# Transformer trunk block: dilated-window attention, causal convolution, gating and layer norm

A Trainium2 kernel in Tile, and a series of changes to it. Each change is traced through the code, then its result is given.

Weights and activations are split into high and low parts, and the tensor engine forms most projections from three products per block, chunk by chunk, in three `mm` PSUM tiles. Twelve units of four head pairs by three dilations run scores, exponentials, transposes and values in a two-deep pipe, and `combine` merges the three dilations of a head pair. A sample phase then streams cached keys and values through a few rotating slots while convolutions and gates run, and the tail normalises the convolution, applies `w_b`, `w_a` and `w_out`, and ends in a layer norm. Most of the large SBUF tiles live in single-buffered tags `S0` to `S23` and `X0` to `X15`, so a new tile obtains a slot only after every access to the earlier tile there. The framework derives that order and the semaphores from tile accesses, with manual edges such as `after_load` added on top.

## The kernel

This version passes the check below.

~~~python
from contextlib import ExitStack
import numpy as np
import concourse.bass as bass
from concourse import mybir
from concourse._compat import with_exitstack
F32 = mybir.dt.float32
F32R = mybir.dt.float32r
AF = mybir.ActivationFunctionType
ALU = mybir.AluOpType
AX = mybir.AxisListType
PSUM = bass.MemoryType.PSUM
DRAM = bass.MemoryType.DRAM
P = 128
D = 1024
KT = D // P
NP_ = 1024
NS = 64
NT = NP_ + NS
CHUNKS = ((0, 384), (384, 352), (736, 352))
GROUPS = ((128, 1), (512, 4), (2048, 16))
ALPHA = 2.0 ** 0.25
EPS = 1e-5
NEG = -1e30
F_AVAL, F_AGATE, F_ZA, F_Q, F_K, F_V, F_ZB, F_GA, F_GB = 0, 8, 16, 24, 36, 48, 60, 64, 72
TCKW = {"schedule_with_timeline_sim": True}
HP = 1500
LP = -800
BURSTS = (((0, 1), (2, 3), (4, 5), (6, 7)), ((0, 1, 2, 3), (4, 5), (6, 7)), ((0, 1, 2, 3), (4, 5, 6, 7)))
SYNC = mybir.DependencyInfo(mybir.DependencyClass.Sync, mybir.DependencyReason.DATA)
V_SLOTS = (14, 15, 16, 17, 19, 21, 22, 23)
B_CONV = (2, 4, 6, 8, 11)
W_CONV = ((5,), (6,), (7,), ())
@with_exitstack
def trunk_kernel(ctx, tc, I, O):
    nc = tc.nc
    sync, act, dve, pool, pe = nc.sync, nc.scalar, nc.vector, nc.gpsimd, nc.tensor
    const = ctx.enter_context(tc.tile_pool(name="const", bufs=1))
    xs = ctx.enter_context(tc.tile_pool(name="xs", bufs=1))
    wp = ctx.enter_context(tc.tile_pool(name="wp", bufs=2))
    sp = ctx.enter_context(tc.tile_pool(name="sp", bufs=1))
    hp = ctx.enter_context(tc.tile_pool(name="hp", bufs=1))
    tiny = ctx.enter_context(tc.tile_pool(name="tiny", bufs=2))
    psm = ctx.enter_context(tc.tile_pool(name="psm", bufs=1, space=PSUM))
    dram = ctx.enter_context(tc.tile_pool(name="dram", bufs=1, space=DRAM))
    uid = [0]
    def nm(s):
        uid[0] += 1
        return f"{s}_{uid[0]}"
    def slot(i, shape, dt=F32, n="s"):
        return sp.tile(shape, dt, tag=f"S{i}", name=nm(n))
    def xslot(i, shape, dt=F32R, n="x"):
        return xs.tile(shape, dt, tag=f"X{i}", name=nm(n))
    def half(tag, shape, bufs, dt=F32):
        return hp.tile(shape, dt, tag=tag, bufs=bufs, name=nm(tag))
    def mm_ps():
        return psm.tile([P, 512], F32, tag="mm", bufs=3, name=nm("mm"))
    def s_ps():
        return psm.tile([P, 2, 512], F32, tag="S", bufs=1, name=nm("S"))
    def pt_ps():
        return psm.tile([P, 512], F32, tag="PT", bufs=2, name=nm("PT"))
    def o_ps():
        return psm.tile([P, 512], F32, tag="O", bufs=1, name=nm("O"))
    raw_first = wp.tile([P, D], F32, tag="raw", name=nm("raw"))
    xraw = [slot(8 + k, [P, NT], n="xraw") for k in range(KT)]
    for q in range(4):
        w = slice(q * 256, (q + 1) * 256)
        sync.dma_start(out=raw_first[:, w], in_=I["w_in"][F_Q][:, w])
        for k in (2 * q, 2 * q + 1):
            sync.dma_start(out=xraw[k][:, :CHUNKS[0][1]], in_=I["xT"][:, k, :CHUNKS[0][1]])
    raw_second = wp.tile([P, D], F32, tag="raw", name=nm("raw"))
    sync.dma_start(out=raw_second, in_=I["w_in"][F_K])
    for c0, cn in CHUNKS[1:]:
        for k in range(KT):
            sync.dma_start(out=xraw[k][:, c0:c0 + cn], in_=I["xT"][:, k, c0:c0 + cn])
    xhi = [xslot(k, [P, NT]) for k in range(KT)]
    xlo = [xslot(8 + k, [P, NT]) for k in range(KT)]
    def split(dst_hi, dst_lo, src):
        h = act.activation(out=dst_hi, in_=src, func=AF.Copy)
        dve.tensor_tensor(out=dst_lo, in0=src, in1=dst_hi.bitcast(F32), op=ALU.subtract)
        return h
    def cload(name, shape):
        t = const.tile(shape, F32, name=nm(name))
        sync.dma_start(out=t, in_=I[name])
        return t
    def load_w(src, n, raw=None, parts=1):
        if raw is None:
            raw = wp.tile([P, D], F32, tag="raw", name=nm("raw"))
            sync.dma_start(out=raw[:, :n], in_=src)
        hi = wp.tile([P, D], F32R, tag="hi", name=nm("hi"))
        lo = wp.tile([P, D], F32R, tag="lo", name=nm("lo"))
        with tc.high_priority(HP):
            for i in range(0, n, n // parts):
                s = split(hi[:, i:i + n // parts], lo[:, i:i + n // parts], raw[:, i:i + n // parts])
            pace(s)
        return hi, lo
    copies = []
    for g, step in ((2, 255), (1, 252), (0, 120)):
        W = GROUPS[g][0]
        for b in range(8):
            for r in range(0, W - 8, step):
                copies.append((O[f"nb{g}"][b, r:r + step], I[f"cache{g}"][b, r + 8:r + 8 + step]))
    credit = [0.0, 0.0]
    def pace(ins):
        credit[0] += credit[1]
        while credit[0] >= 1.0 and copies:
            credit[0] -= 1.0
            dst, src = copies.pop(0)
            with tc.issue_after(ins.ins):
                act.dma_start(out=dst, in_=src)
    w0 = load_w(None, D, raw_first, parts=4)
    for ci, (c0, cn) in enumerate(CHUNKS):
        if ci == 1:
            w1 = load_w(None, D, raw_second)
        for k in range(KT):
            split(xhi[k][:, c0:c0 + cn], xlo[k][:, c0:c0 + cn], xraw[k][:, c0:c0 + cn])
    b_sb = cload("b_in", [P, 80])
    ident = cload("ident", [P, P])
    sel = cload("sel", [P, 32])
    hmask = cload("hmask", [P, 8])
    convw = cload("conv_w", [P, 8, 31])
    convb = cload("conv_b", [P, 8])
    clg = cload("conv_ln_g", [P, 8])
    clb = cload("conv_ln_b", [P, 8])
    ones = const.tile([P, P], F32, name="ones")
    pool.memset(ones, 1.0 / D)
    eps = const.tile([P, 1], F32, name="eps")
    pool.memset(eps, EPS)
    bq8 = const.tile([P, 12], F32, name="bq8")
    dve.tensor_scalar(out=bq8, in0=b_sb[:, F_Q:F_Q + 12], scalar1=0.125, scalar2=None, op0=ALU.mult)
    def proj_chunk(parts, c0, cn):
        ps = mm_ps()
        ops = []
        for hi, lo, xh, xl in parts:
            for k in range(len(xh)):
                w = slice(k * P, (k + 1) * P)
                x = slice(c0, c0 + cn)
                ops += [(hi[:, w], xh[k][:, x]), (hi[:, w], xl[k][:, x]), (lo[:, w], xh[k][:, x])]
        for i, (a, b) in enumerate(ops):
            pe.matmul(ps[:, :cn], a, b, start=(i == 0), stop=(i == len(ops) - 1))
        return ps[:, :cn]
    def proj(parts, evac):
        for ci, (c0, cn) in enumerate(CHUNKS):
            evac(ci, c0, cn, proj_chunk(parts, c0, cn))
    def in_proj(f, evac, w=None):
        hi, lo = w or load_w(I["w_in"][f], D)
        proj([(hi, lo, xhi, xlo)], evac)
    def to_tile(dst, f, d, q=False):
        bias = bq8[:, f - F_Q:f - F_Q + 1] if q else b_sb[:, f:f + 1]
        def ev(ci, c0, cn, ps):
            n = min(cn, NP_ - c0)
            parts = [(dst[:, :NP_].rearrange("p (r i) -> p r i", r=d)[:, :, c0 // d:(c0 + n) // d],
                      ps[:, :n].rearrange("p (i r) -> p r i", r=d))]
            if d == 1:
                parts = [(dst[:, c0:c0 + cn], ps)]
            elif n < cn:
                parts.append((dst[:, NP_:], ps[:, n:]))
            for o, i in parts:
                act.activation(out=o, in_=i, func=AF.Identity, bias=bias, scale=0.125 if q else 1.0)
        return ev
    attn = [None] * 4
    keep = [slot(18, [P, NT], n="keep"), None, slot(20, [P, NT], n="keep")]
    qs = keep[0][:, :12 * NS].rearrange("p (g n) -> p g n", g=12)
    vn = [keep[2][:96, 512 * w:512 * w + 512] for w in range(2)]
    usv = []
    qkv_i = [0]
    rot = {}
    def rotate(key, slots):
        i = rot.get(key, 0)
        rot[key] = i + 1
        return slots[i % len(slots)]
    def qtiles(g):
        out = []
        for t in range(8):
            if g == 0:
                q = slice(t * P, (t + 1) * P)
                k = slice(max(t - 1, 0) * P, (t + 1) * P)
                out.append((q, k, 2 if t else 1, [t - 1, t] if t else [t]))
            elif g == 1:
                n, r = divmod(t, 4)
                q = slice(256 * r + P * n, 256 * r + P * (n + 1))
                k = slice(256 * r, 256 * r + P * (n + 1))
                out.append((q, k, 1 + n, [r, 4 + r] if n else [r]))
            else:
                q = slice(t * P, (t + 1) * P)
                out.append((q, q, 1, [t]))
        return out
    vd = dram.tile([3, NP_, 512], F32, name="vd")
    XP = None
    def project_v(g):
        nonlocal XP
        if XP is None:
            XP = slot(10, [P, KT, 2, NS], F32R, n="xp")
            for k in range(KT):
                pool.tensor_copy(out=XP[:, k, 0], in_=xhi[k][:, NP_:])
                pool.tensor_copy(out=XP[:, k, 1], in_=xlo[k][:, NP_:])
        wh, wl = [], []
        for i in range(4):
            raw = wp.tile([P, D], F32, tag="raw", name=nm("raw"))
            sync.dma_start(out=raw, in_=I["w_v"][g, :, i * D:(i + 1) * D])
            hi = slot(V_SLOTS[2 * i], [P, 2, 512], F32R, n="vhi")
            lo = slot(V_SLOTS[2 * i + 1], [P, 2, 512], F32R, n="vlo")
            with tc.high_priority(HP):
                s = split(hi.rearrange("p a b -> p (a b)"), lo.rearrange("p a b -> p (a b)"), raw)
                pace(s)
            wh += [hi[:, j] for j in range(2)]
            wl += [lo[:, j] for j in range(2)]
        vb = slot(11, [P, 512], n="vb")
        sync.dma_start(out=vb, in_=I["b_v"][g:g + 1].to_broadcast([P, 512]))
        n0 = NP_ - min(GROUPS[g][0], NP_)
        for t in range(9):
            ps = mm_ps()
            st = slot(rotate("vst", (12, 13)), [P, 512], n="vst")
            if t < 8:
                c = slice(t * P, (t + 1) * P)
                ops = []
                for k in range(KT):
                    ops += [(xhi[k][:, c], wh[k]), (xhi[k][:, c], wl[k]), (xlo[k][:, c], wh[k])]
                for i, (a, b) in enumerate(ops):
                    pe.matmul(ps, a, b, start=(i == 0), stop=(i == len(ops) - 1))
                dve.tensor_tensor(out=st, in0=ps, in1=vb, op=ALU.add)
                pool.dma_start(out=vd[g, c], in_=st)
                if t * P >= n0:
                    pool.dma_start(out=O[f"vt{g}"][t * P - n0:(t + 1) * P - n0], in_=st)
            else:
                ops = [(XP[:, k].rearrange("p a n -> p (a n)"), w[k]) for k in range(KT) for w in (wh, wl)]
                for i, (a, b) in enumerate(ops):
                    pe.matmul(ps, a, b, start=(i == 0), stop=(i == len(ops) - 1))
                act.activation(out=st[:NS], in_=ps[NS:], func=AF.Copy)
                dve.tensor_tensor(out=st[:NS], in0=ps[:NS], in1=st[:NS], op=ALU.add)
                dve.tensor_tensor(out=st[:NS], in0=st[:NS], in1=vb[:NS], op=ALU.add)
                for w in range(2):
                    pool.tensor_copy(out=vn[w][32 * g:32 * g + 32], in_=st[32 * w:32 * w + 32])
                pool.dma_start(out=O[f"vt{g}"][NP_ - n0:], in_=st[:NS])
    def load_v(f, g):
        vt = slot(rotate("vt", (6, 7)), [P, 8, P], n="vt")
        src = vd[g, :, f * P:(f + 1) * P]
        if g == 0:
            sync.dma_start(out=vt, in_=src.rearrange("(t p) x -> p t x", p=P))
        elif g == 1:
            for n in range(2):
                sync.dma_start(out=vt[:, 4 * n:4 * n + 4],
                               in_=src[512 * n:512 * n + 512].rearrange("(i r) x -> i r x", r=4))
        else:
            d = src.rearrange("(i t b) x -> b i t x", t=8, b=2)
            for b in range(2):
                sync.dma_start(out=vt[64 * b:64 * b + 64], in_=d[b])
        return vt
    pipe = []
    def visit(burst=None):
        with tc.high_priority(700):
            gate = pipe[-1]["exp"] if pipe else None
            if pipe and "pts" not in pipe[-1]:
                transposes(pipe[-1])
            if len(pipe) == 2 or burst is None:
                values(pipe.pop(0), gate)
            if burst:
                scores(burst, gate)
                pipe.append(burst)
    def together(m, gate):
        tc.add_manual_dep(m.ins, gate.ins.name, SYNC, reason="the row starts complete")
    def scores(x, gate):
        un = x["unit"]
        g, q, k, st, tiles = un["g"], un["q"], un["k"], un["st"], un["tiles"]
        off, n = {}, 0
        for t in x["tiles"]:
            off[t] = n
            n += tiles[t][2] * P
        ps = s_ps()
        for t in x["tiles"]:
            qc, kc, nb, _ = tiles[t]
            for h in range(2):
                hs = slice(64 * h, 64 * h + 64)
                m = pe.matmul(ps[:, h, off[t]:off[t] + nb * P], q[hs, qc], k[hs, kc], start=True, stop=True)
                if gate is not None:
                    together(m, gate)
                    gate = None
        pr = half("P", [P, 2, 512], 2)
        for t in x["tiles"]:
            nk = tiles[t][2] * P
            b0 = 0 if g == 2 else 256 - nk
            c = slice(off[t], off[t] + nk)
            for h in range(2):
                dve.tensor_tensor_reduce(out=pr[:, h, c], in0=ps[:, h, c], in1=un["bias"][:, h, b0:b0 + nk],
                                         scale=-1.0, scalar=3e38, op0=ALU.add, op1=ALU.min,
                                         accum_out=st[:, t, h, 0:1])
        blocks = []
        for t in x["tiles"]:
            c = slice(off[t], off[t] + tiles[t][2] * P)
            for h in range(2):
                x["exp"] = act.activation(out=pr[:, h, c], in_=pr[:, h, c], func=AF.Exp, scale=-1.0,
                                          bias=st[:, t, h, 0:1], accum_out=st[:, t, h, 1:2])
                blocks += [(t, h, j, off[t] + j * P) for j in range(tiles[t][2])]
        x["pr"], x["blocks"] = pr, blocks
    def transposes(x):
        blocks = x["blocks"]
        pts = half("PT", [P, 8, P], 2)
        for i0 in range(0, len(blocks), 4):
            part = blocks[i0:i0 + 4]
            pp = pt_ps()
            for i, (t, h, j, c) in enumerate(part):
                m = pe.transpose(pp[:, i * P:(i + 1) * P], x["pr"][:, h, c:c + P], ident)
                if i0 + i == 0:
                    together(m, x["exp"])
            src = pp[:, :len(part) * P]
            dst = pts[:, i0:i0 + len(part)].rearrange("p a b -> p (a b)")
            if i0:
                x["evac"] = act.activation(out=dst, in_=src, func=AF.Copy)
            else:
                dve.tensor_copy(out=dst, in_=src)
        x["pts"] = pts
    def values(x, gate):
        un = x["unit"]
        g, og, vt = un["g"], un["og"], un["vt"]
        place = {b[:3]: i for i, b in enumerate(x["blocks"])}
        first = True
        for t in x["tiles"]:
            _, _, nb, vb = un["tiles"][t]
            if t % 4 == 0:
                un["po"] = o_ps()
            po = un["po"]
            oc = slice((t % 4) * P, (t % 4 + 1) * P)
            for j in range(nb):
                for h in range(2):
                    m = pe.matmul(po[64 * h:64 * h + 64, oc], vt[:, vb[j], 64 * h:64 * h + 64],
                                  x["pts"][:, place[t, h, j]], start=(j == 0), stop=(j == nb - 1))
                    if first:
                        together(m, x["evac"])
                        if gate is not None and gate is not x["exp"]:
                            together(m, gate)
                        first = False
            if t % 4 == 3:
                t4 = t // 4
                if g == 0:
                    dst, src = og[:, 512 * t4:512 * (t4 + 1)], po
                elif g == 1:
                    dst = og[:, 512 * t4:512 * (t4 + 1)].rearrange("p (i r) -> p r i", r=4)
                    src = po.rearrange("p (r i) -> p r i", r=4)
                else:
                    dst = og.rearrange("p (i c) -> p c i", c=16)[:, 8 * t4:8 * t4 + 8]
                    src = po.rearrange("p (c i) -> p c i", c=8)
                if t4:
                    act.activation(out=dst, in_=src, func=AF.Copy)
                else:
                    dve.tensor_copy(out=dst, in_=src)
        if t == 7 and g:
            s2 = un["st"].rearrange("p t h x -> p t (h x)")
            scr = un["scr"]
            if g == 1:
                d = scr.rearrange("(n i r) x -> i n (r x)", n=2, r=4)
                pool.dma_start(out=d, in_=s2.rearrange("p (n r) x -> p n (r x)", n=2))
            else:
                d = scr.rearrange("(i t b) x -> b i t x", t=8, b=2)
                for b in range(2):
                    pool.dma_start(out=d[b], in_=s2[64 * b:64 * b + 64])
    def prompt_attention(f, g, q, k, vt, scr):
        bias = half("bias", [P, 2, 256], 1)
        sync.dma_start(out=bias, in_=I["pbias"][g, f])
        st = tiny.tile([P, 8, 2, 2], F32, tag="st", bufs=4, name=nm("st"))
        og = slot(rotate("O", (8, 9, 10, 11)), [P, NP_], n="og")
        un = {"g": g, "q": q, "k": k, "vt": vt, "scr": scr, "bias": bias, "st": st, "og": og, "tiles": qtiles(g)}
        for b in BURSTS[g]:
            visit({"unit": un, "tiles": b})
        return og, st if g == 0 else scr
    def combine(f, res):
        stn = tiny.tile([P, 3, 8, 4], F32, tag="stn", bufs=1, name=nm("stn"))
        dve.tensor_copy(out=stn[:, 0].rearrange("p t x -> p (t x)"), in_=res[0][1].rearrange("p t h x -> p (t h x)"))
        for g in (1, 2):
            pool.dma_start(out=stn[:, g], in_=res[g][1].rearrange("(t p) x -> p t x", p=P))
        nmax = stn.rearrange("p g t (h x) -> p g t h x", x=2)[:, :, :, :, 0]
        lsum = stn.rearrange("p g t (h x) -> p g t h x", x=2)[:, :, :, :, 1]
        mn = tiny.tile([P, 8, 2], F32, tag="mn", name=nm("mn"))
        e = tiny.tile([P, 3, 8, 2], F32, tag="e", bufs=1, name=nm("e"))
        el = tiny.tile([P, 3, 8, 2], F32, tag="el", bufs=1, name=nm("el"))
        den = tiny.tile([P, 8, 2], F32, tag="den", name=nm("den"))
        w = tiny.tile([P, 3, 2, 8], F32, tag="w", name=nm("w"))
        dve.tensor_tensor(out=mn, in0=nmax[:, 0], in1=nmax[:, 1], op=ALU.min)
        dve.tensor_tensor(out=mn, in0=mn, in1=nmax[:, 2], op=ALU.min)
        for g in range(3):
            dve.tensor_tensor(out=e[:, g], in0=mn, in1=nmax[:, g], op=ALU.subtract)
        ef = e.rearrange("p g t h -> p (g t h)")
        act.activation(out=ef, in_=ef, func=AF.Exp)
        for g in range(3):
            dve.tensor_tensor(out=el[:, g], in0=e[:, g], in1=lsum[:, g], op=ALU.mult)
        dve.tensor_tensor(out=den, in0=el[:, 0], in1=el[:, 1], op=ALU.add)
        dve.tensor_tensor(out=den, in0=den, in1=el[:, 2], op=ALU.add)
        dve.reciprocal(out=den, in_=den)
        for g in range(3):
            dve.tensor_tensor(out=w[:, g].rearrange("p h t -> p t h"), in0=e[:, g], in1=den, op=ALU.mult)
        pw = pt_ps()
        pe.transpose(pw[:48, :P], w.rearrange("p g h t -> p (g h t)"), ident)
        wt = half("PT", [48, P], 2)
        act.activation(out=wt, in_=pw[:48, :P], func=AF.Copy)
        wd = dram.tile([3, 2, NP_], F32, name=nm("wd"))
        pool.dma_start(out=wd.rearrange("g h (t p) -> (g h t) p", p=P), in_=wt)
        at = attn[f]
        for g in range(3):
            wb = slot(rotate("W", (12, 13)), [P, NP_], n="wb")
            for h in range(2):
                pool.dma_start(out=wb[64 * h:64 * h + 64, :], in_=wd[g, h:h + 1, :].to_broadcast([64, NP_]))
            if g == 0:
                dve.tensor_tensor(out=at[:, :NP_], in0=res[g][0], in1=wb, op=ALU.mult)
            else:
                dve.tensor_tensor(out=wb, in0=res[g][0], in1=wb, op=ALU.mult)
                dve.tensor_tensor(out=at[:, :NP_], in0=at[:, :NP_], in1=wb, op=ALU.add)
    PAD = 30
    cvd = dram.tile([8, P, NT], F32, name="cvd")
    def conv_inputs(c):
        ub = slot(21 + c % 2, [P, PAD + NP_], n="ub")
        us = usv[c % 3]
        pool.memset(ub[:, :PAD], 0.0)
        sync.dma_start(out=us[:, :, :PAD], in_=I["state_conv"][c])
        wg = load_w(I["w_in"][F_AGATE + c], D)
        wv = load_w(I["w_in"][F_AVAL + c], D)
        b = b_sb[:, F_AVAL + c:F_AVAL + c + 1]
        bg = b_sb[:, F_AGATE + c:F_AGATE + c + 1]
        def spans(c0, cn):
            n = min(cn, NP_ - c0)
            out = [(slice(0, n), ub[:, PAD + c0:PAD + c0 + n], lambda a: a)]
            if n < cn:
                out.append((slice(n, cn), us[:, :, PAD:], lambda a: a.rearrange("p (b t) -> p b t", b=8)))
            return out
        for c0, cn in CHUNKS:
            ps = proj_chunk([(*wg, xhi, xlo)], c0, cn)
            for sl, dst, view in spans(c0, cn):
                act.activation(out=dst, in_=view(ps[:, sl]), func=AF.Sigmoid, bias=bg)
        for c0, cn in CHUNKS:
            ps = proj_chunk([(*wv, xhi, xlo)], c0, cn)
            for sl, dst, view in spans(c0, cn):
                dve.scalar_tensor_tensor(out=dst, in0=view(ps[:, sl]), scalar=b, in1=dst, op0=ALU.add, op1=ALU.mult)
        pool.dma_start(out=O["convp"][c], in_=ub[:, NP_:])
        pool.dma_start(out=O["convs"][c], in_=us[:, :, 8:])
        return ub, us
    def conv(c, ub, us):
        acc = slot(23, [P, NT], n="cv")
        accs = acc[:, NP_:].rearrange("p (b t) -> p b t", b=8)
        for j in range(31):
            w = convw[:, c, j:j + 1]
            if j == 0:
                cb = convb[:, c:c + 1]
                dve.tensor_scalar(out=acc[:, :NP_], in0=ub[:, :NP_], scalar1=w, scalar2=cb, op0=ALU.mult, op1=ALU.add)
                dve.tensor_scalar(out=accs, in0=us[:, :, :8], scalar1=w, scalar2=cb, op0=ALU.mult, op1=ALU.add)
            else:
                dve.scalar_tensor_tensor(out=acc[:, :NP_], in0=ub[:, j:j + NP_], scalar=w, in1=acc[:, :NP_],
                                         op0=ALU.mult, op1=ALU.add)
                dve.scalar_tensor_tensor(out=accs, in0=us[:, :, j:j + 8], scalar=w, in1=accs,
                                         op0=ALU.mult, op1=ALU.add)
        pool.dma_start(out=cvd[c], in_=acc)
    snew = dram.tile([3, 8, NS, NS], F32, name="snew")
    def sample_new_scores(f, g, q, k):
        t = half("sb", [NS, 2, NS], 2)
        ps = s_ps()
        for h in range(2):
            hs = slice(64 * h, 64 * h + 64)
            pe.matmul(ps[:NS, h, :NS], q[hs, NP_:], k[hs, NP_:], start=True, stop=True)
        act.activation(out=t, in_=ps[:NS, :, :NS], func=AF.Copy)
        pool.dma_start(out=snew[g, 2 * f:2 * f + 2].rearrange("h q k -> q h k"), in_=t)
    todo = []
    units = [(f, g) for f in range(4) for g in range(3)]
    qk = {}
    def project_qk(u):
        first = w01.pop() if w01 else None
        f, g = units[u]
        i3, d = g * 4 + f, GROUPS[g][1]
        new = [slot(rotate("qkv", (0, 1, 2, 3, 4, 5)), [P, NT], n="qkv") for _ in range(2)]
        evs = [to_tile(new[0], F_Q + i3, d, q=True), to_tile(new[1], F_K + i3, d)]
        if first:
            for c0, cn in CHUNKS:
                for (w, ev) in zip(first, evs):
                    ev(0, c0, cn, proj_chunk([(*w, xhi, xlo)], c0, cn))
        else:
            in_proj(F_Q + i3, evs[0])
            in_proj(F_K + i3, evs[1])
        pool.tensor_copy(out=qs[:, i3, :], in_=new[0][:, NP_:])
        t = new[1]
        dst, n = O[f"kt{g}"][f], min(GROUPS[g][0], NP_)
        if g == 1:
            pool.dma_start(out=dst[:, :n].rearrange("p (r i) -> p r i", r=4),
                           in_=t[:, :NP_].rearrange("p (r i) -> p r i", r=4)[:, :, P:])
            pool.dma_start(out=dst[:, n:], in_=t[:, NP_:])
        else:
            pool.dma_start(out=dst, in_=t[:, NP_ - n:])
        qk[u] = new
    w01 = [(w0, w1)]
    project_qk(0)
    project_qk(1)
    project_v(0)
    credit[1] = 1.7
    for u, (f, g) in enumerate(units):
        if g == 0:
            res = []
        q, k = qk.pop(u)
        sample_new_scores(f, g, q, k)
        scr = None if g == 0 else dram.tile([NP_, 4], F32, name=nm("scr"))
        res.append(prompt_attention(f, g, q, k, load_v(f, g), scr))
        if g == 0 and todo:
            combine(*todo.pop())
        if u + 2 < len(units):
            project_qk(u + 2)
        if u < 2:
            project_v(u + 1)
            if u == 1:
                keep[1] = slot(19, [P, NT], n="keep")
                usv += [keep[i][:, c:c + 304].rearrange("p (b t) -> p b t", b=8)
                        for i, c in ((0, 12 * NS), (1, 0), (1, 304))]
        if u in B_CONV:
            c = B_CONV.index(u)
            cu = conv_inputs(c)
            with tc.high_priority(LP):
                conv(c, *cu)
        if g == 2:
            attn[f] = slot(14 + f, [P, NT], n="attn")
            todo.append((f, res))
    visit()
    visit()
    sbias = slot(6, [P, D], n="sbias")
    sync.dma_start(out=sbias, in_=I["sbias"])
    qf = slot(7, [P, 4, 2, P], n="qf01")
    qf2 = slot(8, [P, 512], n="qf2").rearrange("p (f n) -> p f n", f=4)
    pool.memset(qf, 0.0)
    pool.memset(qf2, 0.0)
    def qfull(g):
        return qf[:, :, g] if g < 2 else qf2
    kvs = [0, 1, 2, 5]
    odt = []
    def kv_load(src, shape):
        t = slot(rotate("kv", kvs), shape, n="kv")
        landed.append(sync.dma_start(out=t, in_=src))
        return t
    landed = []
    def after_load(m):
        tc.add_manual_dep(m.ins, landed[-1].ins.name, SYNC, reason="the burst starts complete")
    def sample_scores(pr):
        w = pr // 2
        nb = half("bias", [P, 96], 1)
        sync.dma_start(out=nb, in_=I["nbias"][:, pr])
        sn = half("sb", [P, 3, 32], 2)
        for r in range(4):
            for g in range(3):
                sync.dma_start(out=sn[32 * r:32 * r + 32, g],
                               in_=snew[g, :, 16 * pr + r:16 * pr + 16:4, 32 * w:32 * w + 32].rearrange("h j k -> j h k"))
        sn = sn.rearrange("p g k -> p (g k)")
        for g in range(3):
            for h2 in range(2):
                hs = slice(64 * h2, 64 * h2 + 64)
                for f in range(4):
                    pool.tensor_copy(
                        out=qfull(g)[hs, f].rearrange("p (r j h) -> p r j h", r=4, j=4)[:, :, :, 2 * f + h2],
                        in_=qs[hs, g * 4 + f, 16 * pr:16 * pr + 16].rearrange("p (j r) -> p r j", r=4))
        ps = s_ps()
        s3, s21 = ps[:, 0], ps[:, 1]
        for f in range(4):
            kt = [kv_load(I["g3k"][pr, f, r2], [P, 2, 512]) for r2 in range(2)]
            for r in range(4):
                rr = slice(32 * r, 32 * r + 32)
                m = pe.matmul(s3[rr, :], qfull(2)[:, f, rr], kt[r // 2][:, r % 2], start=(f == 0), stop=(f == 3),
                              tile_position=(0, rr.start))
                if r == 0:
                    after_load(m)
        for f in range(4):
            kt = kv_load(I["g2k"][pr, f], [P, 4, 256])
            for r in range(4):
                rr = slice(32 * r, 32 * r + 32)
                pe.matmul(s21[rr, :256], qfull(1)[:, f, rr], kt[:, r], start=(f == 0), stop=(f == 3),
                          tile_position=(0, rr.start))
        kt = kv_load(I["g1k"][pr], [P, 4, 256])
        for f in range(4):
            pe.matmul(s21[:, 256:], qfull(0)[:, f], kt[:, f], start=(f == 0), stop=(f == 3))
        s32 = half("P", [P, 2, 512], 2)
        sx = [s32[:, 0], s32[:, 1], sn]
        mx = tiny.tile([P, 8], F32, tag="mx", name=nm("mx"))
        for i, (ps, n, bi) in enumerate(((s3, 512, sbias[:, :512]), (s21, 512, sbias[:, 512:]),
                                         (sn, 96, nb))):
            dve.tensor_tensor_reduce(out=sx[i], in0=ps[:, :n], in1=bi, scale=-1.0, scalar=3e38,
                                     op0=ALU.add, op1=ALU.min, accum_out=mx[:, i:i + 1])
        dve.tensor_reduce(out=mx[:, 3:4], in_=mx[:, 0:3], axis=AX.X, op=ALU.min)
        for i in range(3):
            act.activation(out=sx[i], in_=sx[i], func=AF.Exp, scale=-1.0, bias=mx[:, 3:4],
                           accum_out=mx[:, 4 + i:5 + i])
        dve.tensor_reduce(out=mx[:, 7:8], in_=mx[:, 4:7], axis=AX.X, op=ALU.add)
        dve.reciprocal(out=mx[:, 7:8], in_=mx[:, 7:8])
        return sx, mx
    def sample_values(pr, sx, mx):
        ptw = half("PT", [P, 2, 4, P], 2)
        pts = [ptw[:, 0], ptw[:, 1]]
        for i in range(2):
            pp = pt_ps()
            for j in range(4):
                pe.transpose(pp[:, j * P:(j + 1) * P], sx[i][:, j * P:(j + 1) * P], ident)
            dve.tensor_copy(out=pts[i].rearrange("p a b -> p (a b)"), in_=pp)
        pp = pt_ps()
        pe.transpose(pp[:96, :P], sx[2], ident)
        ptn = half("sb", [96, P], 2)
        act.activation(out=ptn, in_=pp[:96, :P], func=AF.Copy)
        po = o_ps()
        for j in range(4):
            vt = [kv_load(I["g3v"][pr, j, r2], [P, 2, 512]) for r2 in range(2)]
            for r in range(4):
                rr = slice(32 * r, 32 * r + 32)
                m = pe.matmul(po[rr, :], pts[0][:, j, rr], vt[r // 2][:, r % 2], start=(j == 0), stop=False,
                              tile_position=(0, rr.start), skip_group_check=True)
                if r == 0:
                    after_load(m)
        for b2 in range(2):
            vt = [kv_load(I["g2v"][pr, b2, r2], [P, 2, 512]) for r2 in range(2)]
            for r in range(4):
                rr = slice(32 * r, 32 * r + 32)
                m = pe.matmul(po[rr, :], pts[1][:, b2, rr], vt[r // 2][:, r % 2], start=False, stop=False,
                              tile_position=(0, rr.start), skip_group_check=True)
                if r == 0:
                    after_load(m)
        vt = kv_load(I["g1v"][pr], [P, 2, 512])
        for b2 in range(2):
            pe.matmul(po, pts[1][:, 2 + b2], vt[:, b2], start=False, stop=False, skip_group_check=True)
        pe.matmul(po, ptn, vn[pr // 2], start=False, stop=True, skip_group_check=True)
        od = odt[pr // 2][:, pr % 2]
        dve.scalar_tensor_tensor(out=od.rearrange("p (h d) -> p h d", h=8),
                                 in0=po.rearrange("p (h d) -> p h d", h=8), scalar=mx[:, 7:8],
                                 in1=hmask.unsqueeze(2).to_broadcast([P, 8, 64]),
                                 op0=ALU.mult, op1=ALU.mult)
    def sample_out():
        pa = o_ps()
        for pr in range(4):
            pe.matmul(pa[32 * pr:32 * pr + 32], sel, odt[pr // 2][:, pr % 2], start=True, stop=True,
                      tile_position=(0, 32 * pr))
        tok = half("P", [P, 512], 2)
        dve.tensor_copy(out=tok, in_=pa)
        pt = pt_ps()
        for f in range(4):
            pe.transpose(pt[:, f * P:(f + 1) * P], tok[:, f * P:(f + 1) * P], ident)
        for f in range(4):
            act.activation(out=attn[f][:, NP_:].rearrange("p (a t) -> p a t", a=4),
                           in_=pt[:, f * P:(f + 1) * P].rearrange("p (a t) -> p a t", a=4)[:, :, :16], func=AF.Copy)
    sga = dram.tile([8, P, NT], F32, name="sga")
    sgb = dram.tile([8, P, NT], F32, name="sgb")
    sza = dram.tile([8, P, NT], F32, name="sza")
    def gate(f, func, dst):
        st = slot(rotate("gst", GST), [P, NT], n="gst")
        def ev(ci, c0, cn, ps):
            act.activation(out=st[:, c0:c0 + cn], in_=ps, func=func, bias=b_sb[:, f:f + 1])
        in_proj(f, ev)
        pool.dma_start(out=dst, in_=st)
    GST = [3, 4]
    gates = ([(F_GB + i, AF.Sigmoid, sgb[i]) for i in range(8)] + [(F_GA + i, AF.Sigmoid, sga[i]) for i in range(8)]
             + [(F_ZA + i, AF.Silu, sza[i]) for i in range(8)])
    credit[1] = 0.0
    for pr in range(4):
        sc = sample_scores(pr)
        if pr == 0:
            combine(*todo.pop())
            kvs += [9, 10, 11]
            odt += [slot(12 + i, [P, 2, 512], n="od") for i in range(2)]
        for c in W_CONV[pr]:
            u = conv_inputs(c)
            with tc.high_priority(LP):
                conv(c, *u)
        sample_values(pr, *sc)
        for _ in range(4):
            gate(*gates.pop(0))
    sample_out()
    credit[1] = 1.25
    GST[:] = [4, 5]
    cv = []
    for c in range(8):
        t = slot(6 + c, [P, NT], n="cv")
        sync.dma_start(out=t, in_=cvd[c])
        cv.append(t)
    def chan_mean(parts):
        tot = slot(0, [P, NT], n="tot")
        dve.tensor_tensor(out=tot, in0=parts[0], in1=parts[1], op=ALU.add)
        for x in parts[2:]:
            dve.tensor_tensor(out=tot, in0=tot, in1=x, op=ALU.add)
        return tot
    tot = chan_mean(cv)
    mean = slot(1, [P, NT], n="mean")
    for c0, cn in CHUNKS:
        ps = o_ps()
        pe.matmul(ps[:, :cn], ones, tot[:, c0:c0 + cn], start=True, stop=True)
        act.activation(out=mean[:, c0:c0 + cn], in_=ps[:, :cn], func=AF.Copy)
    vtot = slot(2, [P, NT], n="vtot")
    for c in range(8):
        dve.tensor_tensor(out=cv[c], in0=cv[c], in1=mean, op=ALU.subtract)
        if c == 0:
            act.activation(out=vtot, in_=cv[c], func=AF.Square)
        else:
            sq = slot(rotate("sq", (3, 0)), [P, NT], n="sq")
            act.activation(out=sq, in_=cv[c], func=AF.Square)
            dve.tensor_tensor(out=vtot, in0=vtot, in1=sq, op=ALU.add)
    rstd = slot(1, [P, NT], n="rstd")
    var = slot(3, [P, NT], n="var")
    tmp = slot(0, [P, NT], n="tmp")
    for c0, cn in CHUNKS:
        ps = o_ps()
        s = slice(c0, c0 + cn)
        pe.matmul(ps[:, :cn], ones, vtot[:, s], start=True, stop=True)
        dve.tensor_scalar(out=var[:, s], in0=ps[:, :cn], scalar1=EPS, scalar2=None, op0=ALU.add)
        act.activation(out=tmp[:, s], in_=var[:, s], func=AF.Sqrt)
        dve.reciprocal(out=rstd[:, s], in_=tmp[:, s])
    def newton(y, v, t):
        dve.tensor_tensor(out=t, in0=y, in1=y, op=ALU.mult)
        dve.tensor_tensor(out=t, in0=t, in1=v, op=ALU.mult)
        dve.tensor_scalar(out=t, in0=t, scalar1=-0.5, scalar2=1.5, op0=ALU.mult, op1=ALU.add)
        dve.tensor_tensor(out=y, in0=y, in1=t, op=ALU.mult)
    newton(rstd, var, tmp)
    for c in range(8):
        dve.tensor_tensor(out=cv[c], in0=cv[c], in1=rstd, op=ALU.mult)
        act.activation(out=cv[c], in_=cv[c], func=AF.Silu, scale=clg[:, c:c + 1], bias=clb[:, c:c + 1])
    hb_slots = (18, 19, 20, 21, 22, 23, 2, 3)
    hbh, hbl = [], []
    for _ in range(4):
        gate(*gates.pop(0))
    for f in range(4):
        hh = slot(hb_slots[2 * f], [P, NT], F32R, n="hbh")
        hl = slot(hb_slots[2 * f + 1], [P, NT], F32R, n="hbl")
        def ev(ci, c0, cn, ps, f=f, hh=hh, hl=hl):
            s = slice(c0, c0 + cn)
            z = half("sb", [P, 384], 2)
            act.activation(out=z[:, :cn], in_=ps, func=AF.Silu, bias=b_sb[:, F_ZB + f:F_ZB + f + 1])
            dve.tensor_tensor(out=z[:, :cn], in0=z[:, :cn], in1=attn[f][:, s], op=ALU.mult)
            split(hh[:, s], hl[:, s], z[:, :cn])
        in_proj(F_ZB + f, ev)
        hbh.append(hh)
        hbl.append(hl)
        gate(*gates.pop(0))
    def ld(tag, src, c0, cn):
        t = half(tag, [P, 384], 2)
        sync.dma_start(out=t[:, :cn], in_=src[:, c0:c0 + cn])
        return t[:, :cn]
    tf = []
    for i in range(8):
        hi, lo = load_w(I["w_b"][i], 512)
        t = slot((0, 1, 14, 15, 16, 17, 4, 5)[i], [P, NT], n="tf")
        sg = [ld(rotate("sg", ("P", "PT")), sgb[i], c0, cn) for c0, cn in CHUNKS]
        def ev(ci, c0, cn, ps, t=t, sg=sg):
            dve.tensor_tensor(out=t[:, c0:c0 + cn], in0=ps, in1=sg[ci], op=ALU.mult)
        proj([(hi, lo, hbh, hbl)], ev)
        tf.append(t)
    hah, hal = [], []
    for c in range(8):
        hh, hl = xslot(c, [P, NT]), xslot(8 + c, [P, NT])
        for c0, cn in CHUNKS:
            s = slice(c0, c0 + cn)
            z = ld("sb", sza[c], c0, cn)
            dve.tensor_tensor(out=z, in0=z, in1=cv[c][:, s], op=ALU.mult)
            split(hh[:, s], hl[:, s], z)
        hah.append(hh)
        hal.append(hl)
    for i in range(8):
        hi, lo = load_w(I["w_a"][i], D)
        sg = [ld(rotate("sg", ("P", "PT")), sga[i], c0, cn) for c0, cn in CHUNKS]
        def ev(ci, c0, cn, ps, t=tf[i], sg=sg):
            dve.tensor_tensor(out=sg[ci], in0=ps, in1=sg[ci], op=ALU.mult)
            dve.tensor_tensor(out=t[:, c0:c0 + cn], in0=t[:, c0:c0 + cn], in1=sg[ci], op=ALU.add)
        proj([(hi, lo, hah, hal)], ev)
    woh, wol = [], []
    wo_slots = (18, 19, 20, 21, 22, 23, 2, 3, 6, 7, 8, 9, 10, 11, 12, 13)
    for k in range(8):
        raw = wp.tile([P, D], F32, tag="raw", name=nm("raw"))
        sync.dma_start(out=raw, in_=I["w_out"][:, k])
        h = slot(wo_slots[2 * k], [P, D], F32R, n="woh")
        l = slot(wo_slots[2 * k + 1], [P, D], F32R, n="wol")
        pace(split(h, l, raw))
        woh.append(h)
        wol.append(l)
    lng = xslot(0, [P, D], F32, n="lng")
    lnb = xslot(1, [P, D], F32, n="lnb")
    sync.dma_start(out=lng, in_=I["ln_g"].to_broadcast([P, D]))
    sync.dma_start(out=lnb, in_=I["ln_b"].to_broadcast([P, D]))
    while copies:
        dst, src = copies.pop(0)
        act.dma_start(out=dst, in_=src)
    for t in range(9):
        n = min(P, NT - t * P)
        mh = wp.tile([P, 8, P], F32R, tag="hi", name=nm("mh"))
        ml = wp.tile([P, 8, P], F32R, tag="lo", name=nm("ml"))
        for k in range(8):
            split(mh[:, k, :n], ml[:, k, :n], tf[k][:, t * P:t * P + n])
        xr = wp.tile([P, D], F32, tag="raw", name=nm("xr"))
        sync.dma_start(out=xr[:n], in_=I["x"][t * P:t * P + n])
        r = xslot(8 + t % 2, [P, D], F32, n="r")
        bs = tiny.tile([P, 2, 6], F32, tag="bs", name=nm("bs"))
        for hf in range(2):
            ps = mm_ps()
            s = slice(512 * hf, 512 * hf + 512)
            ops = []
            for k in range(8):
                ops += [(mh[:, k, :n], woh[k][:, s]), (mh[:, k, :n], wol[k][:, s]), (ml[:, k, :n], woh[k][:, s])]
            for i, (a, b) in enumerate(ops):
                pe.matmul(ps[:n], a, b, start=(i == 0), stop=(i == len(ops) - 1))
            dve.scalar_tensor_tensor(out=r[:n, s], in0=xr[:n, s], scalar=ALPHA, in1=ps[:n], op0=ALU.mult, op1=ALU.add)
            dve.bn_stats(out=bs[:n, hf], in_=r[:n, s])
        mv = tiny.tile([P, 8], F32, tag="mv", name=nm("mv"))
        dve.bn_aggr(out=mv[:n, 0:2], in_=bs[:n])
        dve.tensor_scalar(out=mv[:n, 2:3], in0=mv[:n, 1:2], scalar1=EPS, scalar2=None, op0=ALU.add)
        act.activation(out=mv[:n, 3:4], in_=mv[:n, 2:3], func=AF.Sqrt)
        dve.reciprocal(out=mv[:n, 4:5], in_=mv[:n, 3:4])
        newton(mv[:n, 4:5], mv[:n, 2:3], mv[:n, 5:6])
        y = xslot(10 + t % 2, [P, D], F32, n="y")
        for hf in range(2):
            s = slice(512 * hf, 512 * hf + 512)
            dve.scalar_tensor_tensor(out=y[:n, s], in0=r[:n, s], scalar=mv[:n, 0:1], in1=lng[:n, s],
                                     op0=ALU.subtract, op1=ALU.mult)
            dve.scalar_tensor_tensor(out=y[:n, s], in0=y[:n, s], scalar=mv[:n, 4:5], in1=lnb[:n, s],
                                     op0=ALU.mult, op1=ALU.add)
            sync.dma_start(out=O["y"][t * P:t * P + n, s], in_=y[:n, s])
def _tables():
    slopes = 2.0 ** (-np.arange(1, 9, dtype=np.float64))
    i = np.arange(P)[:, None]
    j = np.arange(256)[None, :]
    pb = np.full((3, 4, P, 2, 256), NEG, np.float64)
    for g, (w, dil) in enumerate(GROUPS):
        for h in range(8):
            f, hh = divmod(h, 2)
            if g < 2:
                delta = i + P - j
                ok = (delta >= 0) & (delta <= P)
                pb[g, f, :, hh] = np.where(ok, -slopes[h] * delta * dil, NEG)
            else:
                jj = j[:, :P]
                dist = dil * (i - jj)
                ok = (dist >= 0) & (i // 64 == jj // 64)
                pb[g, f, :, hh, :P] = np.where(ok, -slopes[h] * dist, NEG)
    row = np.arange(P)
    r, b2, th, h = row // 32, (row // 16) % 2, (row // 8) % 2, row % 8
    t = 4 * th + r
    sl = slopes[h][:, None]
    sb = np.full((P, 1024), NEG, np.float64)
    c = np.arange(512)
    ok = (c // 256 == b2[:, None]) & ((c // 128) % 2 == th[:, None])
    sb[:, :512] = np.where(ok, -sl * (2048 - 16 * (c % 128)), NEG)
    c = np.arange(256)
    ok = (c // 128 == b2[:, None]) & (c % 128 >= th[:, None])
    sb[:, 512:768] = np.where(ok, -sl * (512 + 4 * th[:, None] - 4 * (c % 128)), NEG)
    ok = (c // 128 == b2[:, None]) & (c % 128 >= t[:, None])
    sb[:, 768:] = np.where(ok, -sl * (128 + t[:, None] - c % 128), NEG)
    nb = np.full((P, 4, 3, 32), NEG, np.float64)
    for pr in range(4):
        c = 32 * (pr // 2) + np.arange(32)
        for g, (w, dil) in enumerate(GROUPS):
            dist = t[:, None] - c % 8
            ok = (c // 8 == 2 * pr + b2[:, None]) & (dist >= 0) & (dist % dil == 0)
            nb[:, pr, g] = np.where(ok, -sl * dist, NEG)
    sel = np.zeros((P, 32))
    sel[row, b2 * 8 + t] = 1.0
    hm = np.zeros((P, 8))
    hm[row, h] = 1.0
    f = np.float32
    return {"pbias": pb.astype(f), "sbias": sb.astype(f), "nbias": nb.reshape(P, 4, 96).astype(f),
            "sel": sel.astype(f), "hmask": hm.astype(f), "ident": np.eye(P, dtype=f)}
def _layout(a):
    c = np.ascontiguousarray
    x = np.concatenate([a["x_prompt"].reshape(NP_, D), a["x_sample"].reshape(NS, D)])
    z = {"x": x, "xT": c(x.T.reshape(KT, P, NT).transpose(1, 0, 2))}
    def wtile(w):
        k, n = w.shape
        return c(w.reshape(k // P, P, n // P, P).transpose(2, 1, 0, 3).reshape(n // P, P, k))
    z["w_in"] = wtile(a["w_in"])
    z["w_v"] = c(a["w_in"][:, F_V * P:F_ZB * P].reshape(KT, P, 3, 512).transpose(2, 1, 0, 3)).reshape(3, P, KT * 512)
    z["b_v"] = c(a["b_in"][F_V * P:F_ZB * P].reshape(3, 512))
    z["w_a"] = wtile(a["w_a"])
    z["w_b"] = wtile(a["w_b"])
    z["w_out"] = c(a["w_out"].reshape(KT, P, D).transpose(1, 0, 2))
    z["b_in"] = c(a["b_in"].reshape(80, P).T)
    z["conv_w"] = c(a["conv_w"].reshape(31, 8, P).transpose(2, 1, 0))
    for n in ("conv_b", "conv_ln_g", "conv_ln_b"):
        z[n] = c(a[n].reshape(8, P).T)
    z["ln_g"] = a["ln_g"].reshape(1, D)
    z["ln_b"] = a["ln_b"].reshape(1, D)
    z["state_conv"] = c(a["state_conv"].reshape(8, 30, 8, P).transpose(2, 3, 0, 1))
    ch = [a["cache_kv_w128"], a["cache_kv_w512"], a["cache_kv_w2048"]]
    for g in range(3):
        z[f"cache{g}"] = ch[g].reshape(8, GROUPS[g][0], D)
    k3 = ch[2].reshape(4, 2, 128, 16, 2, 512)[:, :, :, :8].reshape(4, 2, 128, 2, 4, 2, 512)
    z["g3k"] = c(k3[..., 0, :].reshape(4, 2, 128, 2, 2, 2, 4, P).transpose(0, 6, 4, 7, 5, 1, 3, 2)).reshape(4, 4, 2, P, 2, 512)
    z["g3v"] = c(k3[..., 1, :].reshape(4, 2, 128, 2, 2, 2, 512).transpose(0, 1, 3, 4, 2, 5, 6)).reshape(4, 4, 2, P, 2, 512)
    k2 = ch[1].reshape(4, 2, 128, 4, 2, 512)
    z["g2k"] = c(k2[..., 0, :].reshape(4, 2, 128, 4, 4, P).transpose(0, 4, 5, 3, 1, 2)).reshape(4, 4, P, 4, 256)
    z["g2v"] = c(k2[..., 1, :].reshape(4, 2, 128, 2, 2, 512).transpose(0, 1, 3, 2, 4, 5))
    k1 = ch[0].reshape(4, 2, 128, 2, 512)
    z["g1k"] = c(k1[..., 0, :].reshape(4, 2, 128, 4, P).transpose(0, 4, 3, 1, 2)).reshape(4, P, 4, 256)
    z["g1v"] = c(k1[..., 1, :].transpose(0, 2, 1, 3))
    z.update(_tables())
    return z
_OUTS = {"y": (NT, D), "convp": (8, P, 30), "convs": (8, P, 8, 30)}
for _g, (_w, _d) in enumerate(GROUPS):
    _OUTS[f"kt{_g}"] = (4, P, min(_w, NP_) + NS)
    _OUTS[f"vt{_g}"] = (min(_w, NP_) + NS, 512)
    _OUTS[f"nb{_g}"] = (8, _w - 8, D)
def _unlayout(o):
    c = np.ascontiguousarray
    res = [o["y"][:NP_].reshape(1, NP_, D), o["y"][NP_:].reshape(8, 8, D)]
    kv = []
    for g, (w, _) in enumerate(GROUPS):
        k = min(w, NP_)
        t = o[f"kt{g}"]
        if g:
            d = GROUPS[g][1]
            t = np.concatenate([t[..., :k].reshape(4, P, d, k // d).swapaxes(2, 3).reshape(4, P, k), t[..., k:]], axis=2)
        t = c(t.transpose(2, 0, 1)).reshape(k + NS, 8, 64)
        kv.append(np.stack([t, o[f"vt{g}"].reshape(k + NS, 8, 64)], axis=1))
        res.append(c(kv[g][:k]).reshape(1, k, 2, 8, 64))
    res.append(c(o["convp"].transpose(2, 0, 1)).reshape(1, 30, D))
    for g, (w, _) in enumerate(GROUPS):
        k = min(w, NP_)
        old = o[f"nb{g}"].reshape(8, w - 8, 2, 8, 64)
        res.append(np.concatenate([old, kv[g][k:].reshape(8, 8, 2, 8, 64)], axis=1))
    res.append(c(o["convs"].transpose(2, 3, 0, 1)).reshape(8, 30, D))
    return tuple(res)
def kernel(**inputs):
    import concourse.bacc as _bacc
    import concourse.tile as _tile
    from concourse.bass_utils import run_bass_kernel_spmd as _run
    nc = _bacc.Bacc("TRN2", target_bir_lowering=False, num_devices=1, dynamic_dma_scratch_size=4096)
    arrays = _layout({k: np.asarray(v) for k, v in inputs.items()})
    ins = {k: nc.dram_tensor(f"in_{k}_dram", v.shape, mybir.dt.from_np(v.dtype), kind="ExternalInput").ap()
           for k, v in arrays.items()}
    outs = {k: nc.dram_tensor(f"out_{k}_dram", s, F32, kind="ExternalOutput").ap() for k, s in _OUTS.items()}
    with _tile.TileContext(nc, **TCKW) as tc:
        trunk_kernel(tc, ins, outs)
    nc.finalize()
    r = _run(nc, [{f"in_{k}_dram": v for k, v in arrays.items()}], core_ids=[0])
    return _unlayout({k: np.asarray(r.results[0][f"out_{k}_dram"]) for k in _OUTS})
~~~

## The check

Each version is built for the chip and then run in the instruction-level simulator with its race detector on. The run must end, and the outputs must be finite and agree with the reference within bounds. A version can fail by a data race (a PSUM bank conflict among them), a semaphore race, a deadlock, NaN or inf, wrong values, a read of memory that it has not written, or a refusal by the build. The simulator fills memory that was never written with NaN and refuses most reads of bytes that still belong to an earlier tile. Tile gives a tile its slot at its first write; tiles of one tag take their slots in the order in which the code first writes them, while other ready work may be reordered; a deadlock over slots is found when the kernel is built.

## Change 1, to the kernel above

~~~diff
--- before.py
+++ after.py
@@ -520,7 +520,7 @@
     pool.memset(qf2, 0.0)
     def qfull(g):
         return qf[:, :, g] if g < 2 else qf2
-    kvs = [0, 1, 2, 5]
+    kvs = [0, 1, 2]
     odt = []
     def kv_load(src, shape):
         t = slot(rotate("kv", kvs), shape, n="kv")
~~~

The change shortens `kvs` from four slots to three, so the sample phase's cache loads no longer use slot 5 until and after `kvs += [9, 10, 11]`. Two things are to be checked: whether each load pair that `after_load` gates can sit in two distinct slots whose earlier readers do not wait on it, and whether the `rotate` index stays sound when `kvs` grows mid-count.

The first `sample_scores` makes eight `g3k` loads, four `g2k` loads and one `g1k` load, so `rotate` counts 0 to 12 over three slots. The four pairs get slots (0, 1), (2, 0), (1, 2) and (0, 1), two different ones each. In the second pair, slot 0 held the first pair's tile, read by that pair's matmuls at r = 0 and 1, and `after_load` ties the one at r = 0 to count 1. A gated matmul waits on its own pair, and a load waits on matmuls traced before its pair. The `qkv` tiles of units 9 and 10 that sat in slots 0 to 2 have their scores traced in the unit loop.

`slots[i % len(slots)]` takes the length at the call. `kvs += [9, 10, 11]` runs between counts 12 and 13, and count 13 opens a pair. 13 % 6 and 14 % 6 give slots 1 and 2, last used by the `g2k` tiles of f = 2 and 3. Later pairs are consecutive counts modulo 6, hence distinct. Slots 9 to 11 come next, and `combine`, which reads their `og` tiles, is traced before the list grows.

Verdict: it passes the check.

Result: the version passed the check.

## Change 2, to the kernel above

~~~diff
--- before.py
+++ after.py
@@ -632,16 +632,15 @@
                            in_=pt[:, f * P:(f + 1) * P].rearrange("p (a t) -> p a t", a=4)[:, :, :16], func=AF.Copy)
     sga = dram.tile([8, P, NT], F32, name="sga")
     sgb = dram.tile([8, P, NT], F32, name="sgb")
-    sza = dram.tile([8, P, NT], F32, name="sza")
-    def gate(f, func, dst):
-        st = slot(rotate("gst", GST), [P, NT], n="gst")
+    def gated(f, func, i):
+        st = slot(i, [P, NT], n="gst")
         def ev(ci, c0, cn, ps):
             act.activation(out=st[:, c0:c0 + cn], in_=ps, func=func, bias=b_sb[:, f:f + 1])
         in_proj(f, ev)
-        pool.dma_start(out=dst, in_=st)
-    GST = [3, 4]
-    gates = ([(F_GB + i, AF.Sigmoid, sgb[i]) for i in range(8)] + [(F_GA + i, AF.Sigmoid, sga[i]) for i in range(8)]
-             + [(F_ZA + i, AF.Silu, sza[i]) for i in range(8)])
+        return st
+    def gate(f, dst):
+        pool.dma_start(out=dst, in_=gated(f, AF.Sigmoid, rotate("gst", (3, 4))))
+    gates = [(F_GB + i, sgb[i]) for i in range(8)] + [(F_GA + i, sga[i]) for i in range(8)]
     credit[1] = 0.0
     for pr in range(4):
         sc = sample_scores(pr)
@@ -658,7 +657,6 @@
             gate(*gates.pop(0))
     sample_out()
     credit[1] = 1.25
-    GST[:] = [4, 5]
     cv = []
     for c in range(8):
         t = slot(6 + c, [P, NT], n="cv")
@@ -704,10 +702,8 @@
     for c in range(8):
         dve.tensor_tensor(out=cv[c], in0=cv[c], in1=rstd, op=ALU.mult)
         act.activation(out=cv[c], in_=cv[c], func=AF.Silu, scale=clg[:, c:c + 1], bias=clb[:, c:c + 1])
-    hb_slots = (18, 19, 20, 21, 22, 23, 2, 3)
+    hb_slots = (18, 19, 20, 21, 22, 23, 14, 15)
     hbh, hbl = [], []
-    for _ in range(4):
-        gate(*gates.pop(0))
     for f in range(4):
         hh = slot(hb_slots[2 * f], [P, NT], F32R, n="hbh")
         hl = slot(hb_slots[2 * f + 1], [P, NT], F32R, n="hbl")
@@ -720,7 +716,8 @@
         in_proj(F_ZB + f, ev)
         hbh.append(hh)
         hbl.append(hl)
-        gate(*gates.pop(0))
+    for c in range(8):
+        dve.tensor_tensor(out=cv[c], in0=cv[c], in1=gated(F_ZA + c, AF.Silu, (4, 5, 16, 17)[c % 4]), op=ALU.mult)
     def ld(tag, src, c0, cn):
         t = half(tag, [P, 384], 2)
         sync.dma_start(out=t[:, :cn], in_=src[:, c0:c0 + cn])
@@ -728,7 +725,7 @@
     tf = []
     for i in range(8):
         hi, lo = load_w(I["w_b"][i], 512)
-        t = slot((0, 1, 14, 15, 16, 17, 4, 5)[i], [P, NT], n="tf")
+        t = slot((0, 1, 2, 3, 16, 17, 4, 5)[i], [P, NT], n="tf")
         sg = [ld(rotate("sg", ("P", "PT")), sgb[i], c0, cn) for c0, cn in CHUNKS]
         def ev(ci, c0, cn, ps, t=t, sg=sg):
             dve.tensor_tensor(out=t[:, c0:c0 + cn], in0=ps, in1=sg[ci], op=ALU.mult)
@@ -737,11 +734,7 @@
     hah, hal = [], []
     for c in range(8):
         hh, hl = xslot(c, [P, NT]), xslot(8 + c, [P, NT])
-        for c0, cn in CHUNKS:
-            s = slice(c0, c0 + cn)
-            z = ld("sb", sza[c], c0, cn)
-            dve.tensor_tensor(out=z, in0=z, in1=cv[c][:, s], op=ALU.mult)
-            split(hh[:, s], hl[:, s], z)
+        split(hh, hl, cv[c])
         hah.append(hh)
         hal.append(hl)
     for i in range(8):
@@ -752,7 +745,7 @@
             dve.tensor_tensor(out=t[:, c0:c0 + cn], in0=t[:, c0:c0 + cn], in1=sg[ci], op=ALU.add)
         proj([(hi, lo, hah, hal)], ev)
     woh, wol = [], []
-    wo_slots = (18, 19, 20, 21, 22, 23, 2, 3, 6, 7, 8, 9, 10, 11, 12, 13)
+    wo_slots = (18, 19, 20, 21, 22, 23, 14, 15, 6, 7, 8, 9, 10, 11, 12, 13)
     for k in range(8):
         raw = wp.tile([P, D], F32, tag="raw", name=nm("raw"))
         sync.dma_start(out=raw, in_=I["w_out"][:, k])
~~~

The change drops `sza`, computes the `F_ZA` gates into SBUF and multiplies them into `cv` directly, and reassigns slots in `hb_slots`, `tf` and `wo_slots`. Two things are to be checked: whether slots 14 to 17 are written anew only after the last reads of the `attn` tiles they held, and whether the four `gate` calls per `pr` fill all of `sga` and `sgb`.

`attn[f]` occupies slot 14 + f and is last read through `in1=attn[f][:, s]` in the `F_ZB + f` evacuation. `hbh[3]` and `hbl[3]` now take slots 14 and 15, first written at f = 3, after `attn[0]` and `attn[1]` were read at f = 0 and 1. `gated` takes slots 16 and 17 at c = 2 and 3, after the f = 2 and f = 3 evacuations.

`tf[4]` and `tf[5]` follow in 16 and 17, once the multiplies into `cv[6]` and `cv[7]` have read the gates there. `tf[2]` and `tf[3]` use slots 2 and 3, where `vtot` and `var` ended with the normalisation. `woh[3]` and `wol[3]` enter 14 and 15 after the eight `w_b` projections have read `hbh[3]` and `hbl[3]`.

`gates` holds 8 + 8 = 16 entries, and four pops in each of four `pr` trips take all 16: `sgb` in the first two trips, `sga` in the last two. Each gate fills 384 + 352 + 352 = 1088 columns, the whole of `NT`, before its DMA. Slots 3 and 4 alternate, each released by that DMA.

Verdict: it passes the check.

Result: the version passed the check.

## Change 3, to the kernel above

~~~diff
--- before.py
+++ after.py
@@ -728,7 +728,7 @@
     tf = []
     for i in range(8):
         hi, lo = load_w(I["w_b"][i], 512)
-        t = slot((0, 1, 14, 15, 16, 17, 4, 5)[i], [P, NT], n="tf")
+        t = slot((0, 1, 2, 3, 16, 17, 4, 5)[i], [P, NT], n="tf")
         sg = [ld(rotate("sg", ("P", "PT")), sgb[i], c0, cn) for c0, cn in CHUNKS]
         def ev(ci, c0, cn, ps, t=t, sg=sg):
             dve.tensor_tensor(out=t[:, c0:c0 + cn], in0=ps, in1=sg[ci], op=ALU.mult)
~~~

The change moves the `tf[2]` and `tf[3]` tiles from slots 14 and 15 to slots 2 and 3. Two things are to be checked: whether `hbh[3]` and `hbl[3]` have had their last reads when those `tf` tiles are first written, and whether `tf[2]` and `tf[3]` have had theirs when `wo_slots` puts `woh` and `wol` tiles into slots 2 and 3.

`hb_slots` ends in 2, 3, so `hbh[3]` lies in slot 2 and `hbl[3]` in slot 3. `proj([(hi, lo, hbh, hbl)], ev)` reads both in each of the eight `w_b` passes. `tf[2]` now needs slot 2 for its first write, in `ev` at i = 2, and so waits for the matmuls of i = 7.

The three chunks of i = 2 fill three `mm` tiles, and `bufs=3` allows no fourth. Each is released only by the `ev` multiply that reads it, which is the instruction that writes `tf[2]`. The first chunk of i = 3 therefore gets no `mm` slot, i = 7 is never reached, `hbh[3]` keeps slot 2, and `ev` at i = 2 stays blocked. The circle is closed.

`wo_slots` also puts `woh[3]` and `wol[3]` into 2 and 3, while `tf[2]` and `tf[3]` are read until t = 8. The third `mh` tile needs the release of the first, whose matmuls read `woh[3]`: a second circle. Slot 2 goes to `hbh[3]`, `tf[2]`, `woh[3]` in code order, so the first circle stops the schedule before that one.

Verdict: it deadlocks.

Result: the version deadlocked.

~~~text
DeadlockException: Deadlock detected!
Tile lng_1357_11629 (needed by I-11631, InstDMACopy from kernel.py::766) is waiting for a slot of tag 'X0' of pool 'xs' (bufs=1); all of that tag's slots are held by x_1221_10701.
Tile lnb_1358_11630 (needed by I-11632, InstDMACopy from kernel.py::767) is waiting for a slot of tag 'X1' of pool 'xs' (bufs=1); all of that tag's slots are held by x_1226_10718.
Tile P_1176_10431 (needed by I-10432, InstDMACopy from kernel.py::726) is waiting for a slot of tag 'P' of pool 'hp' (bufs=2); all of that tag's slots are held by P_1165_10373, P_1167_10377.
Tile PT_1177_10433 (needed by I-10434, InstDMACopy from kernel.py::726) is waiting for a slot of tag 'PT' of pool 'hp' (bufs=2); all of that tag's slots are held by PT_1166_10375, PT_1175_10429.
[cut]
~~~

## Change 4, to the kernel above

~~~diff
--- before.py
+++ after.py
@@ -523,7 +523,8 @@
     kvs = [0, 1, 2, 5]
     odt = []
     def kv_load(src, shape):
-        t = slot(rotate("kv", kvs), shape, n="kv")
+        t = slot(kvs[0], shape, n="kv")
+        kvs.append(kvs.pop(0))
         landed.append(sync.dma_start(out=t, in_=src))
         return t
     landed = []
~~~

The change makes `kv_load` take the head of `kvs` and move it to the tail, in place of indexing with `rotate`. Two things are to be checked: whether both tiles of each load pair get distinct slots before and after `kvs += [9, 10, 11]`, and whether slots 9, 10 and 11 are handed out only once `combine` can finish with their `og` tiles.

`kv_load` uses `kvs[0]` and appends it behind, so calls walk the list in a cycle. The 13 loads of the first `sample_scores` use the pairs (0, 1), (2, 5), (0, 1), (2, 5) and then the singles 0, 1, 2, 5, 0. The list is left as [1, 2, 5, 0], and `kvs += [9, 10, 11]` extends the same object to seven different slots. Two successive heads of a cycle of four or seven distinct entries differ, so every pair has two slots. The matmul gated by `after_load` waits on its pair's second load, which waits on readers traced before that pair.

The heads after the extension are (1, 2), (5, 0), (9, 10), (11, 1). Slots 9, 10 and 11 hold the `og` tiles of units 9, 10 and 11, whose last writes stand in the unit loop and the two closing `visit()` calls. `combine` reads them as `res[g][0]` and is traced one line before the extension. Its weights come from `st` and `scr`, and its products go to slots 12, 13 and 17, so it finishes first and releases 9 to 11 to the loads.

Verdict: it passes the check.

Result: the version passed the check.

## Change 5, to the kernel above

~~~diff
--- before.py
+++ after.py
@@ -484,7 +484,6 @@
     project_qk(0)
     project_qk(1)
     project_v(0)
-    credit[1] = 1.7
     for u, (f, g) in enumerate(units):
         if g == 0:
             res = []
~~~

The change removes `credit[1] = 1.7`, so `pace` issues no cache copies during the attention units. Two things are to be checked: whether every entry of `copies` is still issued by the later `pace` calls or the `while copies` loop, and whether nothing else in the kernel relies on those copies having been issued earlier.

`copies` gets 8 × 8 = 64 entries for g = 2, 8 × 2 = 16 for g = 1 and 8 for g = 0, 88 in all. `credit` starts as `[0.0, 0.0]`, so `pace` adds zero through the units, and `credit[1] = 0.0` stands before the `pr` loop. After `sample_out` the rate is 1.25. From there `load_w` runs 12 times for gates and `F_ZB`, 8 times for `w_b` and 8 for `w_a`, and the `woh` loop calls `pace` 8 times. That is 36 calls and 36 × 1.25 = 45 copies. `while copies` issues the other 43 before the final loop.

Each copy moves rows from r + 8 of `I["cache{g}"]` to rows from r of `O["nb{g}"]`. The steps cover 8 × 255 = 2040, 2 × 252 = 504 and 120 rows, exactly W − 8, with no row twice. The sample phase takes its cached data from separate inputs, `g3k` to `g1v`. `tc.issue_after(ins.ins)` makes the copy the later end of its edge, so the activation never waits on it. Only the time of issue moves.

Verdict: it passes the check.

Result: the version passed the check.

## Change 6, on top of change 2

~~~diff
--- before.py
+++ after.py
@@ -523,12 +523,26 @@
     kvs = [0, 1, 2, 5]
     odt = []
     def kv_load(src, shape):
-        t = slot(rotate("kv", kvs), shape, n="kv")
+        t = slot(kvs[0], shape, n="kv")
+        kvs.append(kvs.pop(0))
         landed.append(sync.dma_start(out=t, in_=src))
         return t
     landed = []
     def after_load(m):
         tc.add_manual_dep(m.ins, landed[-1].ins.name, SYNC, reason="the burst starts complete")
+    tiles = []
+    for pr in range(4):
+        tiles += [[(I["g3k"][pr, f, r2], [P, 2, 512]) for r2 in range(2)] for f in range(4)]
+        tiles += [[(I["g2k"][pr, f], [P, 4, 256])] for f in range(4)]
+        tiles += [[(I["g1k"][pr], [P, 4, 256])]]
+        tiles += [[(I["g3v"][pr, j, r2], [P, 2, 512]) for r2 in range(2)] for j in range(4)]
+        tiles += [[(I["g2v"][pr, b2, r2], [P, 2, 512]) for r2 in range(2)] for b2 in range(2)]
+        tiles += [[(I["g1v"][pr], [P, 2, 512])]]
+    loaded = []
+    def take():
+        while tiles and len(loaded) < 2:
+            loaded.append([kv_load(*t) for t in tiles.pop(0)])
+        return loaded.pop(0)
     def sample_scores(pr):
         w = pr // 2
         nb = half("bias", [P, 96], 1)
@@ -549,7 +563,7 @@
         ps = s_ps()
         s3, s21 = ps[:, 0], ps[:, 1]
         for f in range(4):
-            kt = [kv_load(I["g3k"][pr, f, r2], [P, 2, 512]) for r2 in range(2)]
+            kt = take()
             for r in range(4):
                 rr = slice(32 * r, 32 * r + 32)
                 m = pe.matmul(s3[rr, :], qfull(2)[:, f, rr], kt[r // 2][:, r % 2], start=(f == 0), stop=(f == 3),
@@ -601,16 +615,18 @@
                 if r == 0:
                     after_load(m)
         for b2 in range(2):
-            vt = [kv_load(I["g2v"][pr, b2, r2], [P, 2, 512]) for r2 in range(2)]
+            vt = take()
             for r in range(4):
                 rr = slice(32 * r, 32 * r + 32)
                 m = pe.matmul(po[rr, :], pts[1][:, b2, rr], vt[r // 2][:, r % 2], start=False, stop=False,
                               tile_position=(0, rr.start), skip_group_check=True)
                 if r == 0:
                     after_load(m)
-        vt = kv_load(I["g1v"][pr], [P, 2, 512])
+        vt, = take()
         for b2 in range(2):
-            pe.matmul(po, pts[1][:, 2 + b2], vt[:, b2], start=False, stop=False, skip_group_check=True)
+            m = pe.matmul(po, pts[1][:, 2 + b2], vt[:, b2], start=False, stop=False, skip_group_check=True)
+            if b2 == 0:
+                after_load(m)
         pe.matmul(po, ptn, vn[pr // 2], start=False, stop=True, skip_group_check=True)
         od = odt[pr // 2][:, pr % 2]
         dve.scalar_tensor_tensor(out=od.rearrange("p (h d) -> p h d", h=8),
@@ -646,7 +662,7 @@
         sc = sample_scores(pr)
         if pr == 0:
             combine(*todo.pop())
-            kvs += [9, 10, 11]
+            kvs[:0] = [9, 10, 11]
             odt += [slot(12 + i, [P, 2, 512], n="od") for i in range(2)]
         for c in W_CONV[pr]:
             u = conv_inputs(c)
~~~

The change makes `kv_load` cycle `kvs` itself, puts slots 9 to 11 at its head, and prefetches through `take` for the `g3k`, `g2v` and `g1v` loads. Two things are to be checked: whether the groups listed in `tiles` match, in order and shape, the calls that `take` serves, and whether each prefetched group gets slots that no unconsumed group holds.

`tiles` lists, for each `pr`, four `g3k`, four `g2k`, one `g1k`, four `g3v`, two `g2v` and one `g1v` groups. `take` serves `g3k`, then `g2v` and `g1v`, while `g2k`, `g1k` and `g3v` still call `kv_load`. In `sample_scores(0)` four `take` calls load five groups and pop four, so `loaded` keeps the `g2k` group of f = 0. The next call, in `sample_values` at b2 = 0, pops that group: one tile of `[P, 4, 256]`. At r = 0 `vt[r // 2][:, r % 2]` is 256 columns wide against 512 in `po[rr, :]`, and `pe.matmul` refuses it.

For the slots, the cycle is 0, 1, 2, 5. The prefetched `g2k` tile is the ninth load and takes slot 0. The direct `g2k` loads take 1, 2, 5 and, for f = 3, slot 0 again. That load waits for the prefetched tile's reader in `sample_values`, which needs `pts[1]`, hence `s21`, hence the f = 3 matmuls: a circle and a second fault. Slots are assigned on leaving the context, after tracing, so the width mismatch stops the build first.

Verdict: the build refuses it.

Result: the version was refused by the build.

~~~text
AssertionError: matmul output free dimension mismatch: expected 256 (rhs free dimension), but got 512
  line 927, in kernel: trunk_kernel(tc, ins, outs)
  line 671, in trunk_kernel: sample_values(pr, *sc)
  line 621, in sample_values: m = pe.matmul(po[rr, :], pts[1][:, b2, rr], vt[r // 2][:, r % 2], start=False, stop=False,
~~~

## Change 7, to the kernel above

~~~diff
--- before.py
+++ after.py
@@ -658,7 +658,6 @@
             gate(*gates.pop(0))
     sample_out()
     credit[1] = 1.25
-    GST[:] = [4, 5]
     cv = []
     for c in range(8):
         t = slot(6 + c, [P, NT], n="cv")
~~~

The change deletes `GST[:] = [4, 5]`, so the eight gates after `sample_out` keep alternating between slots 3 and 4. Two things are to be checked: whether no `gst` tile must be written to slot 3 while `hbl[3]` there awaits its readers, and whether the `sq` and `var` tiles in slot 3 can be finished with before the first of these gates writes there.

`rotate("gst", GST)` has counted 16 gates by `sample_out`, so counts 16 to 23 follow, and `[3, 4]` gives slot 3 to even counts and slot 4 to odd ones. Counts 16 to 19 stand before the `F_ZB` loop, and the gate at the end of trip f is count 20 + f. Slot 3 is last given to a gate at count 22, f = 2. `hl` at f = 3 is `hb_slots[7]`, slot 3, first written by `split` in that trip, and for that slot it waits on count 22's `pool.dma_start(out=dst, in_=st)`. Count 23 takes slot 4, so `hbl[3]` keeps slot 3 through the eight `w_b` projections.

`rotate("sq", (3, 0))` puts the squares of c = 1, 3, 5 and 7 in slot 3, each read by the add into `vtot`. `var` follows there and is last read in `newton(rstd, var, tmp)`, traced before count 16. Until then that gate's three chunks can hold all three `mm` tiles. The statistics take their PSUM from `o_ps()`, tag `O`, and their data from `cvd`, so `newton` finishes and slot 3 is released to the gate.

Verdict: it passes the check.

Result: the version passed the check.
